# A change to a kernel

A Trainium2 kernel in Tile. Each change is traced through the code before it is run; then its result is given, and at the end why.

## The inputs

From the reference program:

~~~python
D_MODEL = 1024
BATCH = 1
SEQ = 1024
DEPTH = 1
DEC_BATCH = 1
DEC_SEQ = 64
PAST_LEN = 512
CHUNK = 64
Q_BLOCK = 128
NORM_EPS = 1e-6
SSM_D_INNER = 2 * D_MODEL
SSM_HEAD_DIM = 64
SSM_HEADS = SSM_D_INNER // SSM_HEAD_DIM
SSM_GROUPS = 4
SSM_HEADS_PER_GROUP = SSM_HEADS // SSM_GROUPS
SSM_D_STATE = 128
SSM_CONV = 4
SSM_CONV_DIM = SSM_D_INNER + 2 * SSM_GROUPS * SSM_D_STATE
DT_MIN = 1e-3
DT_MAX = 1e-1
ATT_HEADS = 8
ATT_HEAD_DIM = 64
ATT_QK_WIDTH = 2 * ATT_HEADS * ATT_HEAD_DIM
ATT_V_WIDTH = ATT_HEADS * 2 * ATT_HEAD_DIM
ROPE_THETA = 500000.0
ROT_DIM = ATT_HEAD_DIM // 4
D_FF = 2816
FFN_CONV = 3
IN_SIZES = (SSM_D_INNER, SSM_CONV_DIM, SSM_HEADS, ATT_QK_WIDTH, ATT_QK_WIDTH, ATT_V_WIDTH, D_MODEL, D_MODEL)
IN_WIDTH = sum(IN_SIZES)
kernel_name = "hybrid_ssd_diffattn_convffn_stream_step"
~~~

The reference program's inputs, by name, type and shape:

~~~text
x_prompt: float32 [1, 1024, 1024]
x_sample: float32 [1, 64, 1024]
cache_k: float32 [1, 1, 512, 16, 64]
cache_v: float32 [1, 1, 512, 8, 128]
state_ssm: float32 [1, 1, 32, 64, 128]
state_ssm_conv: float32 [1, 1, 3, 3072]
state_ffn_conv: float32 [1, 1, 2, 2816]
norm_mix_w: float32 [1, 1024]
w_in: float32 [1, 1024, 10272]
ssm_conv_w: float32 [1, 4, 3072]
ssm_conv_b: float32 [1, 3072]
ssm_dt_bias: float32 [1, 32]
ssm_a_log: float32 [1, 32]
ssm_d: float32 [1, 32]
ssm_norm_w: float32 [1, 2048]
q_norm_w: float32 [1, 64]
k_norm_w: float32 [1, 64]
lambda_q1: float32 [1, 64]
lambda_k1: float32 [1, 64]
lambda_q2: float32 [1, 64]
lambda_k2: float32 [1, 64]
subln_w: float32 [1, 128]
w_branch_ssm: float32 [1, 2048, 1024]
w_branch_attn: float32 [1, 1024, 1024]
w_out: float32 [1, 1024, 1024]
norm_ffn_w: float32 [1, 1024]
w_up: float32 [1, 1024, 5632]
ffn_conv_w: float32 [1, 3, 2816]
ffn_conv_b: float32 [1, 2816]
w_down: float32 [1, 2816, 1024]
~~~

## The kernel

This version passes the check below. Parts that the changes do not touch are left out, as marked.

~~~python
import math
from itertools import chain
from contextlib import ExitStack
import concourse.bass as bass
import concourse.tile as tile
from concourse import mybir
from concourse._compat import with_exitstack
F32 = mybir.dt.float32
R32 = mybir.dt.float32r
AF = mybir.ActivationFunctionType
ALU = mybir.AluOpType
AX = mybir.AxisListType
PSUM = bass.MemoryType.PSUM
DRAM = bass.MemoryType.DRAM
P = 128
D = 1024
KT = D // P
TP, TS = 1024, 64
T = TP + TS
PAST = 512
WIDE = ((0, 384), (384, 384), (768, 320))
EPS = 1e-6
LAMBDA_INIT = 0.8 - 0.6 * math.exp(0.0)
NEG = -1.0e30
DFF = 2816
FT = DFF // P
NORM = (128, 256, 192, 192, 192, 128)
LN_EXP = "natural_log_exp_and_others"
DOWN = (8, 6, 8)
QW = T // 4
RW = 2 * QW + 4
ROWS = dict(fa=8, fb=8, fu=4, fs=2, fp=2, fh=2)
PARTS = ("b11", "t2", "b21", "t3", "t1", "t4", "b22")
FPADW = 2 + TP + 2 + TS
FCONVW = FPADW - 2
CONV_TILES = 24
B_Q, B_K, B_V, B_Z, B_X, B_G = 0, 8, 16, 20, 36, 60
WMAX = 4 * (256 + 16)
ATT_ORDER = (7, 0, 6, 1, 5, 2, 8, 4, 3)
BG = 8
TURNS = ((0, 1), (2,), (3,), (4,), (5,), (6, 7))
QR = 10
QSQ = 1
BF = 3
NXR = 4
NSQ = 3
QUICK = 400
AT = 4
AHEAD_IN = 100
AHEAD = 100
ZR = 3
LAST = 200
ATT_STEPS = 1.9
SCAN_STEPS = 1.5
BRANCH_AT = 4
def group(g):
    return 16 + g, 20 + g, *range(4 * g, 4 * g + 4)
ORDER = (("g", (15, 14)), ("z", range(4)), ("c", group(0)), ("g", range(13, 7, -1)), ("c", group(1)), ("c", group(2)),
         ("z", range(4, 8)), ("c", group(3)), ("z", range(8, 16)), ("g", range(7, 1, -1)))
O_MIX, O_FFN, O_CW, O_CB, O_SN, O_D = 0, 8, 16, 112, 136, 152
O_QN, O_KN, O_FW, O_FB, O_CS = 168, 176, 184, 250, 272
O_FS, O_DTB, O_AL, O_SUB, O_LAM = 344, 388, 420, 452, 580
N_PRM = 836
@with_exitstack
def hybrid_layer(ctx: ExitStack, tc: tile.TileContext, xT, prm, cst, rope, wvd, win, wbs, wba, wout, wup, wdn,
                 ckT, cv, st0, yT, kT, v, ssm, conv, ffn):
    nc = tc.nc
    V, S, G, PE = nc.vector, nc.scalar, nc.gpsimd, nc.tensor
    act = S.activation
    load = nc.sync.dma_start
    dram = ctx.enter_context(tc.tile_pool(name="dram", bufs=1, space=DRAM))
    cp = ctx.enter_context(tc.tile_pool(name="cp", bufs=1))
    def scratch(name, shape, dt=F32):
        return dram.tile(shape, dt, name=name, tag=name)
# ... lines 75 to 83 left out
    par = cp.tile([P, N_PRM], F32, name="par")
    con = cp.tile([P, 4 * P], F32, name="con")
    ident, ones, tri, blk = (con[:, i * P : (i + 1) * P] for i in range(4))
    eps_t = cp.tile([P, 1], F32, name="eps_t")
    V.memset(eps_t, EPS)
    def col(o):
        return par[:, o : o + 1]
    pm = ctx.enter_context(tc.tile_pool(name="pm", bufs=2, space=PSUM))
    more, at_bank = (None, 0), 0
    def acc(w):
        nonlocal at_bank
        pool, n = more
        at_bank = (at_bank + 1) % (n + 2)
        pool, tag = (pool, "mx") if at_bank < n else (pm, "mm")
        t = pool.tile([P, 512], F32, name=tag, tag=tag)
        return t[:, :w]
    wp = tc.alloc_tile_pool(name="wp", bufs=1, side="right")
    xn_pool = tc.alloc_tile_pool(name="xn", bufs=1, side="right")
    def rows_by_part(name):
        return [[xn_pool.tile([P, KT, w], R32, name=f"{name}_{u}{x}", tag=f"{u}{x}") for u in ("hi", "lo")]
                for x, (c, w) in enumerate(WIDE)]
    xn = rows_by_part("xn")
    extra, turn, ahead, quick = None, 0, AHEAD_IN, QUICK
    def weights(block, k, m, pool=None):
        nonlocal turn
        if pool is None:
            turn = (turn + 1) % 3
        p, b = (pool, 1) if pool is not None else (extra, 1) if extra is not None and turn == 0 else (wp, 2)
        w = p.tile([P, WMAX], F32, name="w_f", tag="w_f", bufs=b)
        hi = p.tile([P, WMAX], R32, name="w_hi", tag="w_hi", bufs=b)
        lo = p.tile([P, WMAX], R32, name="w_lo", tag="w_lo", bufs=b)
        w, hi, lo = (t[:, : k * m].rearrange("p (k m) -> p k m", k=k) for t in (w, hi, lo))
        with tc.high_priority(ahead):
            load(out=w, in_=block.rearrange("p (k m) -> p k m", k=k))
            S.copy(hi, w)
            V.tensor_tensor(out=lo, in0=w, in1=hi, op=ALU.subtract)
        return hi, lo
    def product(ps, terms):
        n = len(terms)
        for i, (a_hi, a_lo, b_hi, b_lo) in enumerate(terms):
            PE.matmul(ps, a_hi, b_hi, start=i == 0, stop=False)
            PE.matmul(ps, a_hi, b_lo, start=False, stop=False)
            PE.matmul(ps, a_lo, b_hi, start=False, stop=i == n - 1)
    def project(block, evac):
        w_hi, w_lo = weights(block, KT, P)
        for (c, w), (hi, lo) in zip(WIDE, xn):
            ps = acc(w)
            product(ps, [(w_hi[:, k], w_lo[:, k], hi[:, k], lo[:, k]) for k in range(KT)])
            with tc.high_priority(quick or ahead):
                evac(ps, c, w)
            yield
    def branch(stage, side, src, wts, gates, adds, out):
        parts = rows_by_part("b")
        for (c, w), (hi, lo) in zip(WIDE, parts):
            for k in range(8):
                if stage is None:
                    for u, t in enumerate((hi, lo)):
                        load(out=t[:, k].bitcast(F32), in_=src[D * u + P * k : D * u + P * (k + 1), c : c + w])
                else:
                    t = stage()[:, :w]
                    load(out=t, in_=src[P * k : P * (k + 1), c : c + w])
                    S.copy(hi[:, k], t)
                    V.tensor_tensor(out=lo[:, k], in0=t, in1=hi[:, k], op=ALU.subtract)
        for ms in TURNS:
            wt = [weights(wts[m], KT, P) for m in ms]
            for (c, w), (hi, lo) in zip(WIDE, parts):
                for m, (w_hi, w_lo) in zip(ms, wt):
                    beside = []
                    for d, r0 in ([(g_sc, gates)] if gates is not None else []) + [(d, 0) for d in adds]:
                        t = side()[:, :w]
                        load(out=t, in_=d[r0 + P * m : r0 + P * (m + 1), c : c + w])
                        beside.append(t)
                    to = beside[0] if beside else side()[:, :w]
                    ps = acc(w)
                    product(ps, [(w_hi[:, k], w_lo[:, k], hi[:, k], lo[:, k]) for k in range(KT)])
                    with tc.high_priority(ahead):
                        if not beside:
                            S.copy(to, ps)
                        elif not adds:
                            V.scalar_tensor_tensor(to, to, 1.0, ps, ALU.add, ALU.mult)
                        else:
                            V.tensor_tensor(out=beside[1], in0=beside[1], in1=ps, op=ALU.add)
                    if adds:
                        V.scalar_tensor_tensor(to, to, 1.0, beside[1], ALU.add, ALU.mult)
                        V.tensor_tensor(out=to, in0=to, in1=beside[2], op=ALU.add)
                    out(m, c, to)
                    yield
    def store(dst):
        return lambda m, c, t: load(out=dst[P * m : P * (m + 1), c : c + t.shape[1]], in_=t)
    def run(gen):
        for _ in gen:
            pass
    def rstd_of(pool, out, mean, w, tag, scale=1.0, top=384, t=None):
        t = t or [pool.tile([P, top], F32, name=f"{tag}{i}", tag=f"{tag}{i}") for i in range(2)]
        u, r = (x[: out.shape[0], :w] for x in t)
        act(u, mean, AF.Ln, bias=eps_t[: out.shape[0]], scale=scale)
        act(r, u, AF.Exp, scale=-0.5)
        act(u, r, AF.Square, scale=math.sqrt(0.5 * scale))
        V.scalar_tensor_tensor(u, mean, EPS / scale, u, ALU.add, ALU.mult)
        V.scalar_tensor_tensor(out, u, -1.5, r, ALU.add, ALU.mult)
    dq = tc.alloc_tile_pool(name="dq", bufs=1)
    nacum, decs = (dq.tile([P, 9, 32], F32, name=n) for n in ("nacum", "decs"))
    dtt = dq.tile([P, 2, 9, 32], F32, name="dtt")
    dt_tok, dtw = dtt[:, 0], dtt[:, 1]
    conv_o = dq.tile([P, CONV_TILES, 6], F32, name="conv_o")
    s1 = ExitStack()
    ps1 = s1.enter_context(tc.tile_pool(name="ps1", bufs=1, space=PSUM))
    more = s1.enter_context(tc.tile_pool(name="psx", bufs=3, space=PSUM)), 3
    def stat(w):
        t = ps1.tile([P, 512], F32, name="st", tag="st", bufs=3)
        return t[:, :w]
    st = tc.alloc_tile_pool(name="st", bufs=1, side="right")
    extra = tc.alloc_tile_pool(name="wx1", bufs=1, side="right")
    first = tc.alloc_tile_pool(name="wx0", bufs=1, side="right")
    with tc.tile_pool(name="nx", bufs=1) as nx:
        S.preload_act_table_set(LN_EXP)
        c = 0
        for x, w in enumerate(NORM):
            xc = nx.tile([P, KT, max(NORM)], F32, name="xc", tag="xc", bufs=3)
            ps = stat(w)
            for k in range(KT):
                load(out=xc[:, k, :w], in_=xT[:, k, c : c + w])
                if x == 0 and k == 3:
                    load(out=con, in_=cst)
            if x == 0:
# ... lines 209 to 211 left out
            for k in range(KT):
                sq = nx.tile([P, max(NORM)], F32, name="nsq", tag="nsq", bufs=NSQ)
                if k % 2:
                    (G if x else V).tensor_tensor(out=sq[:, :w], in0=xc[:, k, :w], in1=xc[:, k, :w], op=ALU.mult)
                else:
                    act(sq[:, :w], xc[:, k, :w], AF.Square)
                PE.matmul(ps, ones, sq[:, :w], start=k == 0, stop=k == KT - 1)
            rs = nx.tile([P, max(NORM)], F32, name="nrs", tag="nrs", bufs=2)
            rstd_of(nx, rs[:, :w], ps, w, "nn", 1.0 / D, max(NORM))
            for k in range(KT):
                xr = nx.tile([P, max(NORM)], F32, name="nxr", tag="nxr", bufs=NXR)
                (G if k % 3 == 2 else V).tensor_tensor(out=xr[:, :w], in0=xc[:, k, :w], in1=rs[:, :w], op=ALU.mult)
                hi, lo = (t[:, k, c % 384 : c % 384 + w] for t in xn[c // 384])
                act(hi, xr[:, :w], AF.Copy, scale=col(O_MIX + k))
                V.scalar_tensor_tensor(lo, xr[:, :w], col(O_MIX + k), hi, ALU.mult, ALU.subtract)
            c += w
    def staged(name):
        return st.tile([P, 384], F32, name=name, tag="zr", bufs=ZR)
    def values(f, dt=None, pools=(None, None)):
        m = 256 if dt is None else 272
        w2 = [weights(win[B_V + 2 * f - 4 + u] if dt is None else wvd[2 * f + u], 4, m, pools[u]) for u in range(2)]
        for i in range(9):
            n = min(P, T - i * P)
# ... lines 235 to 248 left out
    for _ in range(9):
# ... lines 250 to 253 left out
    with tc.tile_pool(name="qk", bufs=1) as qk:
        rp = qk.tile([P, 2, T], F32, name="rp")
        load(out=rp, in_=rope)
        wq8 = qk.tile([P, 8], F32, name="wq8")
        V.tensor_scalar_mul(wq8, par[:, O_QN : O_QN + 8], 0.125)
        def row(name, w=T):
            t = qk.tile([P, T], F32, name=name, tag="qr", bufs=QR)
            return t[:, :w]
        def split_out(src, j, n, to):
            hi = qk.tile([P, T], R32, name="qh", tag="qh", bufs=2)[:, :n]
            lo = qk.tile([P, T], R32, name="ql", tag="ql", bufs=2)[:, :n]
            S.copy(hi, src)
            V.tensor_tensor(out=lo, in0=src, in1=hi, op=ALU.subtract)
            for u, t in enumerate((hi, lo)):
                load(out=to[D * u + P * j : D * u + P * (j + 1), :], in_=t.bitcast(F32))
        def heads(blk0, wcol, to, plain):
            ss = row("ss")
            rows = [row("qr") for _ in range(KT)]
            def block(j):
                r = rows[j]
                def evac(ps, c, w):
                    S.copy(r[:, c : c + w], ps)
                    if j == 0:
                        act(ss[:, c : c + w], ps, AF.Square)
                    else:
                        sq = qk.tile([P, 384], F32, name="qsq", tag="qsq", bufs=QSQ)
                        act(sq[:, :w], ps, AF.Square)
                        V.tensor_tensor(out=ss[:, c : c + w], in0=ss[:, c : c + w], in1=sq[:, :w], op=ALU.add)
                return project(win[blk0 + j], evac)
            tiles = [block(j) for j in range(KT)]
            run(chain(*tiles))
            rs = qk.tile([P, T], F32, name="qrs", tag="qrs")
# ... lines 286 to 289 left out
            def finish(j):
                if plain is not None:
                    load(out=plain[P * j : P * (j + 1), :], in_=rows[j])
                split_out(rows[j], j, T, to)
# ... lines 294 to 298 left out
            for c in (0, T // 2):
                cs = slice(c, c + T // 2)
                t1 = qk.tile([P, T // 2], F32, name="t1", tag="t1")
                t2 = qk.tile([P, T // 2], F32, name="t2", tag="t2")
# ... lines 303 to 311 left out
        def steps():
            small = lambda n: qk.tile([P, 9, 32], F32, name=n, tag=n)
# ... lines 314 to 327 left out
            an = qk.tile([P, 32], F32, name="an")
# ... lines 329 to 359 left out
    more = None, 0
# ... lines 361 to 363 left out
    cv_pool = tc.alloc_tile_pool(name="cv", bufs=1, side="right")
    def gate_tiles(tiles):
        for j in tiles:
            def evac(ps, c, w):
                gt = staged("gt")[:, :w]
                act(gt, ps, AF.Tanh, scale=0.5)
                load(out=g_sc[P * j : P * (j + 1), c : c + w], in_=gt)
            yield from project(win[B_G + j], evac)
    def z_tiles(tiles):
        for j in tiles:
            def evac(ps, c, w):
                zr = staged("zr")[:, :w]
                act(zr, ps, AF.Tanh, scale=0.5)
                V.scalar_tensor_tensor(zr, zr, 1.0, ps, ALU.add, ALU.mult)
                load(out=z_sc[P * j : P * (j + 1), c : c + w], in_=zr)
            yield from project(win[B_Z + j], evac)
    def conv_tiles(tiles):
        for f in tiles:
            tail = None
            def evac(ps, c, w):
                nonlocal tail
                n = min(w, TP - c)
                pre = cv_pool.tile([P, 387], F32, name="pre", tag="pre", bufs=2)
                cc = cv_pool.tile([P, 384], F32, name="cc", tag="cc", bufs=3)
# ... lines 388 to 409 left out
    def stream():
        for kind, which in ORDER:
            yield from {"c": conv_tiles, "z": z_tiles, "g": gate_tiles}[kind](which)
        two = [gate_tiles([j]) for j in (1, 0)]
        for _ in WIDE:
            for u in two:
                yield next(u)
    filler, spare = stream(), 0.0
    def fill(rate):
        nonlocal spare
        spare += rate
        while spare >= 1:
            next(filler, None)
            spare -= 1
    with (tc.tile_pool(name="ak", bufs=1) as ak, tc.tile_pool(name="at", bufs=1) as at,
          tc.tile_pool(name="psc", bufs=1, space=PSUM) as psc, tc.tile_pool(name="psa", bufs=1, space=PSUM) as pa):
        def head_tiles(h):
            def fetch(name, n, b, parts):
                t = ak.tile([P, n], R32, name=name, tag=name, bufs=b)
                for lo, src in parts:
                    load(out=t[lo : lo + src.shape[0]].bitcast(F32), in_=src)
                return t
# ... lines 432 to 438 left out
            v_t = ak.tile([P, 9, P], F32, name="v_t", tag="v_t", bufs=2)
            load(out=v_t[:, :8], in_=v[0:TP, P * h : P * (h + 1)].rearrange("(a p) e -> p a e", p=P))
            load(out=v_t[:TS, 8], in_=v[TP:T, P * h : P * (h + 1)])
            cv_t = ak.tile([P, 4, P], F32, name="cv_t", tag="cv_t", bufs=1)
            load(out=cv_t, in_=cv[:, P * h : P * (h + 1)].rearrange("(a p) e -> p a e", p=P))
            return q_t, kh_t, kl_t, ch_t, cl_t, v_t, cv_t
        def attend(h, i, tiles, o_t, ssq, s0):
# ... lines 446 to 448 left out
            sm = at.tile([P, 2], F32, name="sm", tag="sm", bufs=3)
            mx = at.tile([P, 2], F32, name="mx", tag="mx", bufs=3)
            both = None
            sc = []
            for c in range(2):
                if nk <= 512:
                    if both is None:
                        both = psc.tile([P, 1024], F32, name="sc", tag="sc", bufs=2)
                    ps = both[:, 512 * c : 512 * c + 512]
                else:
                    ps = psc.tile([P, 1024], F32, name="sc", tag="sc", bufs=2)
# ... lines 460 to 480 left out
            for c in range(2):
                p_t = at.tile([P, 1024], F32, name="p_t", tag="p_t", bufs=4)
# ... lines 483 to 491 left out
            for b0 in range(0, nb, 4):
                pt = pa.tile([P, 512], F32, name="pt", tag="pt", bufs=2)
                a4 = at.tile([P, 512], F32, name="a_t", tag="a_t", bufs=AT)
# ... lines 495 to 508 left out
            po = pa.tile([P, 512], F32, name="po", tag="pt", bufs=2)
# ... lines 510 to 521 left out
        def head_out(h, o_t, ssq, s0):
            ms, rs, t0, t1 = (at.tile([P, 9], F32, name=n, tag=n, bufs=2) for n in ("ms", "ors", "on0", "on1"))
# ... lines 524 to 530 left out
            V.tensor_tensor(out=t1, in0=ms, in1=t0, op=ALU.mult)
            V.scalar_tensor_tensor(rs, t1, 1.5, t0, ALU.add, ALU.mult)
            for b0 in range(0, 9, 4):
                pt = pa.tile([P, 512], F32, name="pt2", tag="pt", bufs=2)
                top = min(9, b0 + 4)
                for i in range(b0, top):
                    n = min(P, T - i * P)
                    V.scalar_tensor_tensor(o_t[:n, i], o_t[:n, i], rs[:n, i : i + 1], wsub[:n], ALU.mult, ALU.mult)
                    PE.transpose(pt[:, (i - b0) * P : (i - b0) * P + n], o_t[:n, i], ident[:n, :n])
                w = min(T, top * P) - b0 * P
                hi, lo = (at.tile([P, 512], R32, name=n, tag="a_t", bufs=AT)[:, :w] for n in ("oh", "ol"))
                S.copy(hi, pt[:, :w])
                V.tensor_tensor(out=lo, in0=pt[:, :w], in1=hi, op=ALU.subtract)
                for u, t in enumerate((hi, lo)):
                    load(out=o_sc[D * u + P * h : D * u + P * (h + 1), b0 * P : b0 * P + w], in_=t.bitcast(F32))
        tiles = head_tiles(0)
        lam = at.tile([P, 4], F32, name="lam")
        lt = at.tile([P, 512], F32, name="lt", tag="a_t", bufs=AT)[:, :64]
        wsub = at.tile([P, P], F32, name="wsub")
# ... lines 550 to 555 left out
        nlam = at.tile([P, 1], F32, name="nlam")
        V.tensor_tensor(out=nlam, in0=lam[:, 1:2], in1=lam[:, 0:1], op=ALU.subtract)
        V.tensor_scalar_add(nlam, nlam, -LAMBDA_INIT)
        late = []
        for h in range(8):
            if h:
                tiles = head_tiles(h)
            o_t = at.tile([P, 9, P], F32, name="o_t", tag="o_t", bufs=2)
            ssq = at.tile([P, 9], F32, name="ssq", tag="ssq", bufs=2)
            s0 = at.tile([P, 9], F32, name="s0", tag="s0", bufs=2)
            V.memset(ssq, 1.0)
            V.memset(s0, 1.0)
            last = None
            for x, i in enumerate(ATT_ORDER):
                unit = attend(h, i, tiles, o_t, ssq, s0)
                next(unit)
                if last is not None:
                    run(last)
                last = unit
                for f in late:
                    f()
                late = []
                fill(ATT_STEPS)
            run(last)
            late = [lambda h=h, o=o_t, q=ssq, s=s0: head_out(h, o, q, s)]
        late[0]()
    with (tc.tile_pool(name="sin", bufs=1) as sin, tc.tile_pool(name="sp", bufs=1) as sp,
          tc.tile_pool(name="psi", bufs=1, space=PSUM) as psi, tc.tile_pool(name="pss", bufs=1, space=PSUM) as pss):
        more = psi, 1
        def fetch(g, c, w):
            t = sin.tile([P, 6, 384], F32, name="in", tag="in", bufs=2)
            z = sin.tile([P, 4, 384], F32, name="zin", tag="zin", bufs=2)[:, :, :w]
            four = slice(4 * P * g, 4 * P * (g + 1))
            for u in range(2):
                load(out=t[:, u, :w], in_=x_sc[P * (16 + 4 * u + g) : P * (17 + 4 * u + g), c : c + w])
            for d, src in ((t[:, 2:, :w], x_sc), (z, z_sc)):
                load(out=d, in_=src[four, c : c + w].rearrange("(j p) t -> p j t", p=P))
            return t[:, 0:2], t[:, 2:6], z
        def front(g, ch, o, bx, xs):
            L = P if ch < 8 else TS
            c0, cs = P * ch, slice(o, o + L)
            h8 = slice(8 * g, 8 * g + 8)
            bc = sin.tile([P, 8, P], F32, name="bc", tag="bc", bufs=4)
            load(out=bc[:, :, :L], in_=a_sc[h8, c0 : c0 + L].unsqueeze(0).to_broadcast([P, 8, L]))
            e2 = sp.tile([P, 4, P], F32, name="e2", tag="e2", bufs=3)
# ... lines 601 to 603 left out
            tr = psi.tile([P, 512], F32, name="tr", tag="tr")
            for j in range(4):
                PE.transpose(tr[:L, P * j : P * (j + 1)], xs[:, j, cs], ident)
            cb = psi.tile([P, 512], F32, name="cb", tag="cb")
            PE.transpose(cb[:L, 0:P], bx[:, 0, cs], ident)
            PE.matmul(cb[:L, P : P + L], bx[:, 0, cs], bx[:, 1, cs], start=True, stop=True)
            b_cb = sp.tile([P, 2 * P], F32, name="b_cb", tag="b_cb", bufs=3)
            S.copy(b_cb[:L, : P + L], cb[:L, : P + L])
            xx = sp.tile([P, 2, 8, 64], F32, name="xx", tag="xx", bufs=2)
# ... lines 613 to 620 left out
        def back(g, ch, bx, y, state, start, L, cs, bc, e2, b_cb, xdt, xw):
            h8 = slice(8 * g, 8 * g + 8)
            yi = psi.tile([P, 4, P], F32, name="yi", tag="yi")
# ... lines 624 to 628 left out
            if state is not None:
                ye = pss.tile([P, 4, P], F32, name="ye", tag="ye")
# ... lines 631 to 633 left out
                V.tensor_tensor(out=y[:, :, cs], in0=y[:, :, cs], in1=yi[:, :, :L], op=ALU.add)
            else:
                S.copy(y[:, :, cs], yi[:, :, :L])
            up = pss.tile([P, 512], F32, name="stp", tag="stp")
            PE.matmul(up, b_cb[:L, :P], xw[:L].rearrange("p e q -> p (e q)"), start=True, stop=True)
            new = sp.tile([P, 512], F32, name="state", tag="state", bufs=2)
            if state is None:
                S.copy(new, up)
            else:
                G.tensor_tensor(out=new.rearrange("p (e q) -> p e q", e=8), in0=state.rearrange("p (e q) -> p e q", e=8),
                                in1=decs[:, ch, h8].unsqueeze(2).to_broadcast([P, 8, 64]), op=ALU.mult)
# ... lines 645 to 648 left out
        def gated(g, c, w, xs, zt, y):
            for j in range(4):
                V.scalar_tensor_tensor(y[:, j], xs[:, j, :w], col(O_D + 4 * g + j), y[:, j], ALU.mult, ALU.add)
            G.tensor_tensor(out=y, in0=y, in1=zt, op=ALU.mult)
            act(zt, y, AF.Square)
            G.tensor_tensor(out=zt[:, 0:2], in0=zt[:, 0:2], in1=zt[:, 2:4], op=ALU.add)
            G.tensor_tensor(out=zt[:, 0], in0=zt[:, 0], in1=zt[:, 1], op=ALU.add)
        def normed(g, c, w, xs, zt, y):
            rows = slice(4 * P * g, 4 * P * (g + 1))
            part = lambda d: d[rows, c : c + w].rearrange("(j p) t -> p j t", p=P)
            ps = psi.tile([P, 512], F32, name="gst", tag="cb")[:, :w]
            PE.matmul(ps, ones, zt[:, 0], start=True, stop=True)
            rs = sp.tile([P, 384], F32, name="grs", tag="grs", bufs=2)[:, :w]
            with tc.high_priority(ahead):
                S.copy(rs, ps)
            rstd_of(sp, rs, rs, w, "gn", 0.25 / 512)
            for j in range(4):
                V.scalar_tensor_tensor(y[:, j], y[:, j], col(O_SN + 4 * g + j), rs, ALU.mult, ALU.mult)
            load(out=part(y_sc), in_=y)
        def scan():
            spans = [(g, c, w) for g in range(4) for c, w in WIDE]
            steps = [(i, g, c, w, o) for i, (g, c, w) in enumerate(spans) for o in range(0, w, P)]
            got, due = [fetch(*x) for x in spans[:2]], None
            def begin(i, g, c, w, o):
                return front(g, (c + o) // P, o, *got[i][:2])
            coming = begin(*steps[0])
            for n, (i, g, c, w, o) in enumerate(steps):
                now, coming = coming, begin(*steps[n + 1]) if n + 1 < len(steps) else None
                if c == 0 and o == 0:
                    state = None
                    start = sp.tile([P, 512], F32, name="start", tag="start")
                    load(out=start, in_=st0[:, 512 * g : 512 * (g + 1)])
                yield i
                bx, xs, zt = got[i]
                if o == 0:
                    y = sp.tile([P, 4, 384], F32, name="y", tag="y", bufs=2)
                state = back(g, (c + o) // P, bx, y, state, start, *now)
                if o == 1 * P and due is not None:
                    normed(*due)
                if c + o + P >= min(c + w, T):
# ... lines 689 to 692 left out
                    if i + 2 < len(spans):
                        got.append(fetch(*spans[i + 2]))
                    yield i
            with tc.high_priority(LAST):
                gated(*due)
                normed(*due)
            yield i
        def stage():
            return bs.tile([P, 384], F32, name="b_f", tag="b_f", bufs=BF)
        def side():
            return bs.tile([P, 384], F32, name="b_g", tag="b_g", bufs=BG)
        def branch_tiles():
            nonlocal bs
            cv_pool.release()
            st.release()
            bs = tc.alloc_tile_pool(name="bs", bufs=1, side="right")
            yield from branch(None, side, o_sc, wba, D, (), store(m_sc))
            yield from branch(stage, side, y_sc[:D], wbs[0], None, (), store(n_sc))
        bs, late = None, chain(filler, branch_tiles())
        for i in scan():
            if i == BRANCH_AT and late is not None:
                filler, late = late, None
            fill(SCAN_STEPS)
        load(out=conv, in_=conv_o)
        run(filler)
    more = None, 0
    dq.release()
    units = tc.alloc_tile_pool(name="un", bufs=1)
    def unit(pool, tag):
        return pool.tile([P, 4, QW], R32, name=tag, tag=tag)
    mix = [[[unit(units, f"m{q}{h}{x}") for x in range(2)] for h in range(2)] for q in range(4)]
    def mixed(m, c, t):
        w = t.shape[1]
        for q in range(c // QW, -(-(c + w) // QW)):
            a, b = max(c, QW * q), min(c + w, QW * (q + 1))
            hi, lo = (u[:, m % 4, a - QW * q : b - QW * q] for u in mix[q][m // 4])
            S.copy(hi, t[:, a - c : b - c])
            V.tensor_tensor(out=lo, in0=t[:, a - c : b - c], in1=hi, op=ALU.subtract)
    run(branch(stage, side, y_sc[D:], wbs[1], 0, (n_sc, m_sc), mixed))
    bs.release()
    xn_pool.release()
    beyond = tc.alloc_tile_pool(name="un2", bufs=1, side="right")
    rows = tc.alloc_tile_pool(name="rw", bufs=1)
    psf = ctx.enter_context(tc.tile_pool(name="psf", bufs=1, space=PSUM))
    more = psf, 5
    free = [(beyond, f"n{i}") for i in range(12)] + [(units, f"m{q}{h}{x}") for q in range(4) for h in range(2) for x in range(2)]
    taken = [(n, s) for s, n in ((0, "b11"), (1, "b11"), (0, "b21"), (1, "b21"), (0, "t2"), (0, "t3"), (0, "t1"), (0, "t4"),
                                 (0, "b22"), (1, "t2"), (1, "t3"), (1, "t1"), (1, "t4"), (1, "b22"))]
    home = {at: free[2 * i : 2 * i + 2] for i, at in enumerate(taken)}
    def row(tag, name, dt=F32):
        return rows.tile([P, RW], dt, name=name, tag=tag, bufs=ROWS[tag])
    def couple(t):
        return t[:, : 2 * QW].rearrange("p (a t) -> p a t", a=2)
    def split(hi, lo, src):
        S.copy(hi, src)
        V.tensor_tensor(out=lo, in0=src, in1=hi, op=ALU.subtract)
    x1 = [[] for _ in range(4)]
    sums = [None] * 4
    B = {}
    def output(m, quarters):
        w_hi, w_lo = weights(wout[m], KT, P)
        for q in quarters:
            cs = slice(QW * q, QW * (q + 1))
            if m == 0:
                sums[q] = row("fp", "s1")[:, :QW]
            if m % 2 == 0:
                x1[q].append(couple(row(("fa", "fb")[q % 2], "x1")))
            x = x1[q][m // 2][:, m % 2]
            load(out=x, in_=xT[:, m, cs])
            ps = acc(QW)
            product(ps, [(w_hi[:, k], w_lo[:, k], *(u[:, k % 4] for u in mix[q][k // 4])) for k in range(KT)])
            V.scalar_tensor_tensor(x, ps, 0.5, x, ALU.mult, ALU.add)
            load(out=x1_sc[P * m : P * (m + 1), cs], in_=x)
            if m == 0:
                act(sums[q], x, AF.Square)
            else:
                sq = row("fh", "sq")[:, :QW]
                act(sq, x, AF.Square)
                G.tensor_tensor(out=sums[q], in0=sums[q], in1=sq, op=ALU.add)
    def norm(q):
        ps = psf.tile([P, 512], F32, name="st2", tag="st2")[:, :QW]
        PE.matmul(ps, ones, sums[q], start=True, stop=True)
        rs = rows.tile([P, QW], F32, name="rs", tag="rs", bufs=1)
        rstd_of(rows, rs, ps, QW, "n2", 1.0 / D, t=[row("fu", "n2") for _ in range(2)])
        for k in range(KT):
            x = x1[q][k // 2][:, k % 2]
            V.scalar_tensor_tensor(x, x, col(O_FFN + k), rs, ALU.mult, ALU.mult)
    def part(name, s, src):
        hi, lo = B[name, s] = [unit(*at) for at in home[name, s]]
        for j in range(2):
            js = slice(2 * j, 2 * j + 2)
            split(hi[:, js], lo[:, js], src[j])
    def differences(s, eng):
        b11, b21, b12, b22 = x1[s][:2], x1[s][2:], x1[2 + s][:2], x1[2 + s][2:]
        t2 = [couple(row("fs", "t2")) for _ in range(2)]
        for j in range(2):
            eng.tensor_tensor(out=b11[j], in0=b12[j], in1=b11[j], op=ALU.subtract)
        for j in range(2):
            V.tensor_tensor(out=t2[j], in0=b22[j], in1=b11[j], op=ALU.subtract)
        part("t2", s, t2)
        for j in range(2):
            G.tensor_tensor(out=b12[j], in0=b22[j], in1=b12[j], op=ALU.subtract)
        part("t1", s, b11)
        part("t3", s, b12)
        for j in range(2):
            V.tensor_tensor(out=b21[j], in0=b21[j], in1=t2[j], op=ALU.subtract)
        part("t4", s, b21)
        part("b22", s, b22)
    def left_parts(f):
        a = []
        for r in range(2):
            w = wp.tile([P, WMAX], F32, name="w_f", tag="w_f", bufs=2)
            load(out=w[:, :1024], in_=wup[f + r * FT])
            a += [w[:, :512], w[:, 512:1024]]
        q11, q12, q21, q22 = a
        s1, s2 = (row("fs", n)[:, :512] for n in ("ws1", "ws2"))
        G.tensor_tensor(out=s1, in0=q21, in1=q22, op=ALU.add)
        G.tensor_tensor(out=s2, in0=s1, in1=q11, op=ALU.subtract)
        def own(src):
            hi, lo = (row("fa", n, R32)[:, :512] for n in ("wh", "wl"))
            split(hi, lo, src)
            return hi, lo
        yield own(q11)
        yield own(s2)
        yield own(q12)
        G.tensor_tensor(out=q21, in0=q11, in1=q21, op=ALU.subtract)
        yield own(q21)
        t = [wp.tile([P, WMAX], R32, name=n, tag=n, bufs=2) for n in ("w_hi", "w_lo")]
        for i, src in enumerate((s1, q22)):
            hi, lo = (x[:, 512 * i : 512 * i + 512] for x in t)
            split(hi, lo, src)
            yield hi, lo
        G.tensor_tensor(out=s2, in0=q12, in1=s2, op=ALU.subtract)
        hi, lo = (wp.tile([P, WMAX], R32, name=n, tag=n, bufs=2)[:, :512] for n in ("w_hi", "w_lo"))
        split(hi, lo, s2)
        yield hi, lo
    for m in range(KT):
        output(m, (0, 1))
    for q in range(2):
        norm(q)
        part("b11", q, x1[q][:2])
        part("b21", q, x1[q][2:])
    for m in range(KT):
        output(m, (2,))
    norm(2)
    differences(0, G)
    for m in range(KT):
        output(m, (3,))
    ready = list(left_parts(0))
    norm(3)
    differences(1, V)
    ffn_o = rows.tile([P, FT, 4], F32, name="ffn_o")
    def hidden_row(r):
        name, s = PARTS[r % 14 // 2], r % 2
        hi, lo = (unit(*at) for at in home[name, s])
        for j in range(2):
            t = couple(row("fb", "hr"))
            load(out=t, in_=h_sc[P * r : P * (r + 1), 2 * QW * j : 2 * QW * (j + 1)].rearrange("p (a t) -> p a t", a=2))
            split(hi[:, 2 * j : 2 * j + 2], lo[:, 2 * j : 2 * j + 2], t)
        return [u.rearrange("p a t -> p (a t)") for u in (hi, lo)]
    hid = []
    SIDES = [(p, s) for p in range(7) for s in range(2)]
    FIRST = [(p, s) for p in (0, 2) for s in range(2)] + [(p, s) for s in range(2) for p in (1, 3, 4, 5, 6)]
    for f in range(FT):
        coming, after = left_parts(f + 1) if f + 1 < FT else iter(()), []
        pre = [row("fp", "pre") for _ in range(2)]
        hb = [row("fh", "hb") for _ in range(2)]
        u1, u2 = (couple(row("fu", n)) for n in ("u1", "u2"))
        G.memset(pre[0][:, 0:2], 0.0)
        G.tensor_copy(pre[1][:, 482:484], par[:, O_FS + 2 * f : O_FS + 2 * f + 2])
        banks = {}
        def pile(key, p, s, start):
            if start:
                banks[key, s] = acc(QW)
            ps, w, b = banks[key, s], ready[p], B[PARTS[p], s]
            for k in range(4):
                c = slice(P * k, P * (k + 1))
                for i, (x, y) in enumerate(((0, 0), (0, 1), (1, 0))):
                    PE.matmul(ps, w[x][:, c], b[y][:, k], start=start and k == i == 0, stop=k == 3 and i == 2,
                              skip_group_check=not start)
            return ps
        def gate(h):
            n = 544 + 2 * h
            cc = row("fb", "cc")
            cw = lambda i: col(O_FW + 3 * f + i)
            act(cc[:, :n], pre[h][:, :n], AF.Identity, bias=col(O_FB + f), scale=cw(0))
            for i in range(1, 3):
                V.scalar_tensor_tensor(cc[:, :n], pre[h][:, i : i + n], cw(i), cc[:, :n], ALU.mult, ALU.add)
            act(cc[:, :n], cc[:, :n], AF.Silu)
            return cc
        def put(h, cc):
            for o, d, n in ((0, 0, 544),) if h == 0 else ((0, 0, 480), (480, 482, 64)):
                G.tensor_tensor(out=hb[h][:, o : o + n], in0=hb[h][:, o : o + n], in1=cc[:, d : d + n], op=ALU.mult)
            load(out=h_sc[P * f : P * (f + 1), 544 * h : 544 * (h + 1)], in_=hb[h][:, :544])
        for p, s in FIRST if f == 0 else SIDES:
            qs = slice(QW * s, QW * (s + 1))
            if p == 0:
                S.copy(u1[:, s], pile("a", p, s, True))
            elif p == 1:
                V.tensor_tensor(out=u2[:, s], in0=pile("b", p, s, True), in1=u1[:, s], op=ALU.add)
            elif p == 2:
                S.copy(pre[0][:, 2 + QW * s : 2 + QW * (s + 1)], pile("a", p, s, False))
                if s == 1:
                    G.tensor_copy(pre[1][:, 0:2], pre[0][:, 544:546])
                    cc0 = gate(0)
            elif p == 3:
                V.tensor_tensor(out=u1[:, s], in0=pile("b", p, s, False), in1=u1[:, s], op=ALU.add)
            elif p == 4:
                V.tensor_tensor(out=hb[1][:, qs], in0=pile("c", p, s, True), in1=u1[:, s], op=ALU.add)
            elif p == 5:
                V.tensor_tensor(out=hb[0][:, qs], in0=pile("d", p, s, True), in1=u1[:, s], op=ALU.add)
                if s == 1:
                    put(0, cc0)
            else:
                ps = pile("c", p, s, False)
                for o, d, n in ((0, 2, QW),) if s == 0 else ((0, 2 + QW, 208), (208, 484, 64)):
                    V.tensor_tensor(out=pre[1][:, d : d + n], in0=ps[:, o : o + n], in1=u2[:, s, o : o + n], op=ALU.add)
            if s == 1:
                x = next(coming, None)
                if x is not None:
                    after.append(x)
                if f + 1 == FT and p < 4:
                    hid += [hidden_row(len(hid) + i) for i in range(2)]
        G.tensor_copy(ffn_o[:, f, 0:2], pre[1][:, 480:482])
        G.tensor_copy(ffn_o[:, f, 2:4], pre[1][:, 546:548])
        put(1, gate(1))
        ready = after + list(coming)
    load(out=ffn, in_=ffn_o)
    k0, path = 0, (x1_sc, x2_sc, x3_sc, yT)
    for g, n in enumerate(DOWN):
        while len(hid) < min(FT, k0 + n):
            hid.append(hidden_row(len(hid)))
        for m in range(KT):
            o = 1024 * k0 + P * n * m
            w_hi, w_lo = weights(wdn[:, o : o + P * n], n, P)
            for c, w in WIDE:
                x = row("fa", "xa")[:, :w]
                load(out=x, in_=path[g][P * m : P * (m + 1), c : c + w])
                ps = acc(w)
                product(ps, [(w_hi[:, i], w_lo[:, i], *(u[:, c : c + w] for u in hid[k0 + i])) for i in range(n)])
                V.tensor_tensor(out=x, in0=x, in1=ps, op=ALU.add)
                load(out=path[g + 1][P * m : P * (m + 1), c : c + w], in_=x)
            if g < 2 and len(hid) < FT and (g == 0 and len(hid) < 14 or g == 1):
                hid.append(hidden_row(len(hid)))
        k0 += n
    rows.release()
    beyond.release()
    units.release()
    wp.release()
def pack(inputs):
    import numpy as np
    A = {k: np.asarray(a) for k, a in inputs.items()}
    def blocks(w, m=P):
        k, n = w.shape
        return np.ascontiguousarray(w.reshape(k // P, P, n // m, m).transpose(2, 1, 0, 3).reshape(n // m, P, -1))
    def rows(v):
        return v.reshape(-1, P).T
    w = A["w_in"][0]
    cut = np.cumsum([0, 2048, 3072, 32, 1024, 1024, 1024, 1024, 1024])
    z, xbc, dt, q, k, v, gs, ga = (w[:, a:b] for a, b in zip(cut[:-1], cut[1:]))
    by_dim = lambda x: x.reshape(D, 16, 64).transpose(0, 2, 1).reshape(D, D)
    vb = v.reshape(2, 4, P, 4, 256).transpose(3, 0, 2, 1, 4)
    db = dt.reshape(2, 4, P, 2, 16).transpose(3, 0, 2, 1, 4)
    wvd = np.concatenate([vb[:2], db], 4).reshape(4, P, -1)
    vb = vb[2:].reshape(4, P, 1024)
# ... lines 958 to 960 left out
    for n in DOWN:
        s = wd[P * k0 : P * (k0 + n)].reshape(n, P, 8, P).transpose(1, 2, 0, 3)
        parts.append(s.reshape(P, -1))
        k0 += n
    x = np.concatenate([A["x_prompt"][0], A["x_sample"][0]], 0)
    rep = lambda a: np.broadcast_to(a.reshape(1, -1), (P, a.size))
    hd = lambda a: np.repeat(a.reshape(8, 8).T, 16, axis=0)
    prm = np.concatenate([
        rows(A["norm_mix_w"][0]), rows(A["norm_ffn_w"][0]),
        A["ssm_conv_w"][0].reshape(4, 24, P).transpose(2, 1, 0).reshape(P, 96), rows(A["ssm_conv_b"][0]),
        rows(A["ssm_norm_w"][0]), rows(np.repeat(A["ssm_d"][0], 64)),
        hd(A["q_norm_w"][0]), hd(A["k_norm_w"][0]),
        A["ffn_conv_w"][0].reshape(3, FT, P).transpose(2, 1, 0).reshape(P, 3 * FT), rows(A["ffn_conv_b"][0]),
        A["state_ssm_conv"][0, 0].reshape(3, 24, P).transpose(2, 1, 0).reshape(P, 72),
        A["state_ffn_conv"][0, 0].reshape(2, FT, P).transpose(2, 1, 0).reshape(P, 2 * FT),
        rep(A["ssm_dt_bias"][0]), rep(A["ssm_a_log"][0]), rep(A["subln_w"][0]),
        rep(A["lambda_q1"][0]), rep(A["lambda_k1"][0]), rep(A["lambda_q2"][0]), rep(A["lambda_k2"][0]),
# ... lines 978 to 986 left out
    return {
        "xT": f(x.T.reshape(KT, P, T).transpose(1, 0, 2)), "prm": f(prm), "cst": f(cst), "rope": f(rope),
        "wvd": f(wvd), "win": f(win), "wbs": f(blocks(A["w_branch_ssm"][0]).reshape(8, P, 2, 1024).transpose(2, 0, 1, 3)),
        "wba": f(blocks(A["w_branch_attn"][0])), "wout": f(blocks(A["w_out"][0])), "wup": f(blocks(A["w_up"][0])),
        "wdn": f(np.concatenate(parts, 1)),
        "ckT": f(A["cache_k"][0, 0].transpose(2, 1, 0).reshape(D, PAST)),
# ... lines 993 to 995 left out
_OUTS = [((D, T), "float32"), ((D, T), "float32"), ((T, D), "float32"), ((2, P, 2 * D), "float32"),
         ((P, CONV_TILES, 6), "float32"), ((P, FT, 4), "float32")]
def unpack(got):
    import numpy as np
# ... lines 1000 to 1010 left out
def kernel(**inputs):
    import numpy as _np
    import concourse.bacc as _bacc
    import concourse.tile as _tile
    from concourse import mybir as _mybir
    from concourse.bass_utils import run_bass_kernel_spmd as _run
    nc = _bacc.Bacc("TRN2", target_bir_lowering=False, num_devices=1)
    arrays, args = {}, []
    for name, a in pack(inputs).items():
        arrays[f"in_{name}_dram"] = a
        args.append(nc.dram_tensor(f"in_{name}_dram", a.shape, _mybir.dt.from_np(a.dtype), kind="ExternalInput").ap())
    for i, (shape, dtype) in enumerate(_OUTS):
        dt = _mybir.dt.from_np(_np.dtype(dtype))
        args.append(nc.dram_tensor(f"out_{i}_dram", shape, dt, kind="ExternalOutput").ap())
    with _tile.TileContext(nc, schedule_with_timeline_sim=True) as tc:
# ... lines 1026 to 1029 left out
~~~

## The check

Each version is built for the chip and then run in the instruction-level simulator with its race detector on. The run must end, and the outputs must be finite and agree with the reference within bounds. A version can fail by a data race, a semaphore race, a deadlock, NaN or inf, wrong values, a read of memory that it has not written, or a refusal by the build. The simulator fills memory that was never written with NaN and refuses most reads of bytes that still belong to an earlier tile. Tile gives a tile its slot at its first write; tiles of one tag take their slots in the order in which the code first writes them, while other ready work may be reordered; a deadlock over slots is found when the kernel is built.

## Change 1, to the kernel above

~~~diff
--- before.py
+++ after.py
@@ -28,8 +28,7 @@
 LN_EXP = "natural_log_exp_and_others"
 DOWN = (8, 6, 8)
 QW = T // 4
-RW = 2 * QW + 4
-ROWS = dict(fa=8, fb=8, fu=4, fs=2, fp=2, fh=2)
+ROWS = dict(fa=8, fb=8, fu=4, fs=2, fp=3, fh=2)
 PARTS = ("b11", "t2", "b21", "t3", "t1", "t4", "b22")
 FPADW = 2 + TP + 2 + TS
 FCONVW = FPADW - 2
@@ -734,13 +733,13 @@
     beyond = tc.alloc_tile_pool(name="un2", bufs=1, side="right")
     rows = tc.alloc_tile_pool(name="rw", bufs=1)
     psf = ctx.enter_context(tc.tile_pool(name="psf", bufs=1, space=PSUM))
-    more = psf, 5
+    more = ctx.enter_context(tc.tile_pool(name="psm", bufs=5, space=PSUM)), 5
     free = [(beyond, f"n{i}") for i in range(12)] + [(units, f"m{q}{h}{x}") for q in range(4) for h in range(2) for x in range(2)]
     taken = [(n, s) for s, n in ((0, "b11"), (1, "b11"), (0, "b21"), (1, "b21"), (0, "t2"), (0, "t3"), (0, "t1"), (0, "t4"),
                                  (0, "b22"), (1, "t2"), (1, "t3"), (1, "t1"), (1, "t4"), (1, "b22"))]
     home = {at: free[2 * i : 2 * i + 2] for i, at in enumerate(taken)}
     def row(tag, name, dt=F32):
-        return rows.tile([P, RW], dt, name=name, tag=tag, bufs=ROWS[tag])
+        return rows.tile([P, 2 * QW + 4 * (tag in ("fb", "fp"))], dt, name=name, tag=tag, bufs=ROWS[tag])
     def couple(t):
         return t[:, : 2 * QW].rearrange("p (a t) -> p a t", a=2)
     def split(hi, lo, src):
@@ -749,8 +748,11 @@
     x1 = [[] for _ in range(4)]
     sums = [None] * 4
     B = {}
+    kept = {}
     def output(m, quarters):
-        w_hi, w_lo = weights(wout[m], KT, P)
+        if quarters[0] != 3:
+            kept[m] = weights(wout[m], KT, P)
+        w_hi, w_lo = kept[m]
         for q in quarters:
             cs = slice(QW * q, QW * (q + 1))
             if m == 0:
@@ -772,8 +774,10 @@
     def norm(q):
         ps = psf.tile([P, 512], F32, name="st2", tag="st2")[:, :QW]
         PE.matmul(ps, ones, sums[q], start=True, stop=True)
-        rs = rows.tile([P, QW], F32, name="rs", tag="rs", bufs=1)
-        rstd_of(rows, rs, ps, QW, "n2", 1.0 / D, t=[row("fu", "n2") for _ in range(2)])
+        t = [row("fu", "n2") for _ in range(2)]
+        rs = t[1][:, :QW]
+        rstd_of(rows, rs, ps, QW, "n2", 1.0 / D, t=t)
+        yield
         for k in range(KT):
             x = x1[q][k // 2][:, k % 2]
             V.scalar_tensor_tensor(x, x, col(O_FFN + k), rs, ALU.mult, ALU.mult)
@@ -826,22 +830,28 @@
         hi, lo = (wp.tile([P, WMAX], R32, name=n, tag=n, bufs=2)[:, :512] for n in ("w_hi", "w_lo"))
         split(hi, lo, s2)
         yield hi, lo
+    def first_half():
+        for q in range(2):
+            yield from norm(q)
+            yield
+            part("b11", q, x1[q][:2])
+            yield
+            part("b21", q, x1[q][2:])
+            yield
     for m in range(KT):
         output(m, (0, 1))
-    for q in range(2):
-        norm(q)
-        part("b11", q, x1[q][:2])
-        part("b21", q, x1[q][2:])
-    for m in range(KT):
-        output(m, (2,))
-    norm(2)
+    todo = first_half()
+    for m, qs in *((m, (2, 3)) for m in range(6)), (6, (2,)), (7, (2,)), (6, (3,)), (7, (3,)):
+        output(m, qs)
+        next(todo, None)
+    run(todo)
+    left = {0: list(left_parts(0))}
+    coming = left_parts(1)
+    run(norm(2))
     differences(0, G)
-    for m in range(KT):
-        output(m, (3,))
-    ready = list(left_parts(0))
-    norm(3)
-    differences(1, V)
-    ffn_o = rows.tile([P, FT, 4], F32, name="ffn_o")
+    run(norm(3))
+    differences(1, G)
+    ffn_o = tri[:, : 4 * FT].rearrange("p (f c) -> p f c", c=4)
     def hidden_row(r):
         name, s = PARTS[r % 14 // 2], r % 2
         hi, lo = (unit(*at) for at in home[name, s])
@@ -850,11 +860,7 @@
             load(out=t, in_=h_sc[P * r : P * (r + 1), 2 * QW * j : 2 * QW * (j + 1)].rearrange("p (a t) -> p a t", a=2))
             split(hi[:, 2 * j : 2 * j + 2], lo[:, 2 * j : 2 * j + 2], t)
         return [u.rearrange("p a t -> p (a t)") for u in (hi, lo)]
-    hid = []
-    SIDES = [(p, s) for p in range(7) for s in range(2)]
-    FIRST = [(p, s) for p in (0, 2) for s in range(2)] + [(p, s) for s in range(2) for p in (1, 3, 4, 5, 6)]
-    for f in range(FT):
-        coming, after = left_parts(f + 1) if f + 1 < FT else iter(()), []
+    def pair(f):
         pre = [row("fp", "pre") for _ in range(2)]
         hb = [row("fh", "hb") for _ in range(2)]
         u1, u2 = (couple(row("fu", n)) for n in ("u1", "u2"))
@@ -864,7 +870,7 @@
         def pile(key, p, s, start):
             if start:
                 banks[key, s] = acc(QW)
-            ps, w, b = banks[key, s], ready[p], B[PARTS[p], s]
+            ps, w, b = banks[key, s], left[f][p], B[PARTS[p], s]
             for k in range(4):
                 c = slice(P * k, P * (k + 1))
                 for i, (x, y) in enumerate(((0, 0), (0, 1), (1, 0))):
@@ -884,7 +890,9 @@
             for o, d, n in ((0, 0, 544),) if h == 0 else ((0, 0, 480), (480, 482, 64)):
                 G.tensor_tensor(out=hb[h][:, o : o + n], in0=hb[h][:, o : o + n], in1=cc[:, d : d + n], op=ALU.mult)
             load(out=h_sc[P * f : P * (f + 1), 544 * h : 544 * (h + 1)], in_=hb[h][:, :544])
-        for p, s in FIRST if f == 0 else SIDES:
+        at = yield
+        for _ in range(14):
+            p, s = at
             qs = slice(QW * s, QW * (s + 1))
             if p == 0:
                 S.copy(u1[:, s], pile("a", p, s, True))
@@ -907,16 +915,48 @@
                 ps = pile("c", p, s, False)
                 for o, d, n in ((0, 2, QW),) if s == 0 else ((0, 2 + QW, 208), (208, 484, 64)):
                     V.tensor_tensor(out=pre[1][:, d : d + n], in0=ps[:, o : o + n], in1=u2[:, s, o : o + n], op=ALU.add)
+                if s == 1:
+                    G.tensor_copy(ffn_o[:, f, 0:2], pre[1][:, 480:482])
+                    G.tensor_copy(ffn_o[:, f, 2:4], pre[1][:, 546:548])
+                    put(1, gate(1))
+            at = yield
+    def begun(f):
+        u = pair(f)
+        next(u)
+        return u
+    def more_left(f):
+        x = next(coming, None)
+        if x is not None:
+            left.setdefault(f, []).append(x)
+    hid = []
+    pairs = [begun(0), begun(1)]
+    early = [(p, s) for p in (0, 2) for s in range(2)]
+    rest = [[(p, s) for s in range(2) for p in (1, 3, 4, 5, 6)], [(p, s) for p in (1, 3, 4, 5, 6) for s in range(2)]]
+    for at in early:
+        pairs[0].send(at)
+        if at[1] == 1 and at[0] == 0:
+            more_left(1)
+    for _ in range(2):
+        more_left(1)
+    for at in early:
+        pairs[1].send(at)
+    for i, at in enumerate(rest[0]):
+        pairs[0].send(at)
+        if i >= 6:
+            more_left(1)
+    left[1] += coming
+    for f in range(1, FT):
+        coming = left_parts(f + 1) if f + 1 < FT else iter(())
+        u = pairs[1] if f == 1 else begun(f)
+        for p, s in rest[1] if f == 1 else [(p, s) for p in range(7) for s in range(2)]:
+            u.send((p, s))
             if s == 1:
-                x = next(coming, None)
-                if x is not None:
-                    after.append(x)
+                more_left(f + 1)
                 if f + 1 == FT and p < 4:
                     hid += [hidden_row(len(hid) + i) for i in range(2)]
-        G.tensor_copy(ffn_o[:, f, 0:2], pre[1][:, 480:482])
-        G.tensor_copy(ffn_o[:, f, 2:4], pre[1][:, 546:548])
-        put(1, gate(1))
-        ready = after + list(coming)
+        if f + 1 < FT:
+            left.setdefault(f + 1, []).extend(coming)
+        del left[f]
     load(out=ffn, in_=ffn_o)
     k0, path = 0, (x1_sc, x2_sc, x3_sc, yT)
     for g, n in enumerate(DOWN):
~~~

### Trace

1. The diff, hunk by hunk.
- `RW` goes; `fp` becomes 3.
- `more` becomes a new PSUM pool `psm`, `bufs=5`; `row` widths become 544, or 548 for `fb` and `fp`.
- `output` keeps weights in `kept` and reuses them when `quarters[0] == 3`.
- `norm` becomes a generator; `rs` becomes `t[1][:, :QW]`.
- `first_half` interleaves norm and parts of quarters 0 and 1 with outputs of quarters 2 and 3. `left_parts(0)` moves ahead of `norm(2)`. `differences(1)` uses G. `ffn_o` becomes a view of `tri`.
- The loop body becomes generator `pair(f)`, fed by `send`; weights come from `left[f]`; the tail of each f moves into p == 6, s == 1.
- Pairs 0 and 1 start together; the rest run one by one.

2. PSUM. `pm` has one tag and 2 banks, `psf` now has only `st2` and 1 bank, and `psm` has `mx` with 5. The sum is 8 banks, which the Trainium skill gives per partition. The attention and scan pools closed with their `with` blocks; the close of `s1` is left out, but the later `psc` and `psa` pools already need that room. In the old text `mx` had one slot under `psf`; now five match the 5 in `acc`. Fits.

3. SBUF, in bytes per partition, each tile padded to 32.
- `cp`: 3360 + 2048 + 32 = 5440.
- `wp`: 6 × 4352 = 26112. `units`: 16 × 4352 = 69632. `beyond`: 12 × 4352 = 52224.
- `rows` after: 16 × 2176 + 11 × 2208 = 34816 + 24288 = 59104. Before: 26 × 2208 + 1088 + 352 = 58848.
- Total after: 212512, against about 208 KiB usable. It fits with about 300 to spare, with growth of 256. Lines 75 to 83 are left out and could hold another `cp` tile; the visible sum fits.

4. Widths. `gate(1)` reads `pre[h][:, i : i + n]` up to 2 + 546 = 548: `fp` has 548. `cc[:, :546]` is in `fb`, 548. `hb` ends at 544, u1/u2 and t2 at 544, ws and own at 512, xa at 384. No index passes its tile, and every later use of `row` is printed.

5. `kept`. For m = 0..5 with (2, 3), `quarters[0]` is 2, so weights load anew. Then 6 and 7 load for quarter 2 and are reused for quarter 3. Two sets live at once; `wp` has `bufs=2`, and no `weights` call falls between. That `extra` is None by then is in left-out lines, but `wx1` lies above `st` on the right side and `st` is already released. Right values, enough slots.

6. `norm` in place. In `rstd_of`, u is `t[0]` and r is `t[1]`. The last line becomes out = (u - 1.5) * r with out equal to r. Exact overlap, elementwise, two tensor inputs: the half-split port mode that the Trainium skill warns about for overlapping operands is for single-source ops. r's earlier reader, the Square, precedes. Harmless.

7. `sums` in `fp`: `sums[0]`, `[1]`, `[2]` fill 3 slots, and `output(0, (2, 3))` asks a fourth for `sums[3]`. Does this lock? Slot 0 frees after norm(0)'s matmul, written just afterwards by `next(todo)`. That matmul needs only quarter 0 squares and `st2`, so it is ready work that can go first. `sq` tiles of m = 1, q = 3 may hold one `fh` slot meanwhile, but norm(0) needs none. No cycle.

8. `left_parts(0)` before `differences(0)`: can `fs` and `fa` lock? `fa` holds 4 tiles of `x1[0]` and 4 of `x1[2]`, all 8. `ws1`, `ws2` take both `fs` slots. `own(s2)` needs `fa`; `fa` frees through `differences(0)`, which needs `fs` for t2. It looks circular. However, `ws1` is read by `s2 = s1 - q11` and by the split into the `w_hi` tile, neither of which needs `fa`. So one `fs` slot frees. t2[0] takes it, is split, is read by `b21[0] - t2[0]`, and frees; t2[1] follows. b11, b12, b21 and b22 then split into their homes and release all 8 `fa` slots. The own tiles get them, and `ws2` is released. norm(2) needs neither tag. The suspicion closes.

9. Homes. `b11` and `b21` of both s use n0 to n7 of `beyond`, untouched by `mix`. From (0, "t1") on, homes reuse `m...` tags; each waits for the release of the `mix` tile in its tag, whose readers, the outputs of that tile's quarter, are all written before. Nothing stale.

10. Generator counts. `first_half` yields 8 times for 10 calls with a default. `pair` yields once before and once after each of 14 items, so the fourteenth `send` stops at a yield, without StopIteration. Pair 0 gets 4 + 10, pair 1 4 + 10, later f 14. `more_left(1)` is called 1 + 2 before pair 1's early work, which needs `left[1][0]` and `[2]`: present. Four more calls at i = 6..9 give 7. For f = 1, five calls and then `extend(coming)` fill `left[2]` to 7. `more_left` reads the rebound `coming`.

11. Slots with two pairs open. `fp`: pair 1's `pre[1]` is the fourth tile; it waits for pair 0's `pre[0]`, which is finished by pair 0's early gate and the G copy of columns 544:546, neither depending on pair 1. `fu`: four tiles, four slots. `fh`: pair 1 writes `hb` only in `rest[1]`, after pair 0's `put`s. `fa`: `left[1][2]` needs slots of `left[0][1]` or `[3]`. Those free after p = 1 (s = 1, i = 5) or p = 3 in `rest[0]`, written after pair 1's p = 2, whose matmuls wait. `rest[0]` is ready work; are its banks available?

12. Bank order: a0, a1, a0', a1', b0, c0, d0, then b1 as the eighth, in the tag of a0, already evacuated. With b1 done, `left[0][1]` frees, `left[1][2]` is written, and a0', a1' finish. c1 and d1 then follow in tags whose earlier tiles drain. In the steady loop 8 groups per f pass through 7 banks; c0, held longest, closes at p = 6, before its bank recurs as the next b1. No lock.

13. Values. c opens at p = 4 and accumulates at p = 6 in its own bank, so no other `start` clears its bits. u1 changes at p = 3 after u2 took it at p = 1, in both rest orders. The tail runs at (6, 1), last in every order, when `pre[1]` 0:548 is full: 0:2, 2:274, 274:482, 482:484, 484:548. `put(0)` precedes it. Sound.

14. `ffn_o` takes 88 of `tri`'s 128 columns; later matmuls do not read `tri`. Earlier readers of `tri` are in left-out lines, but Tile orders the writes after them. All 22 × 4 entries are written before the `ffn` store. G touches SBUF only, and `differences(1, G)` is elementwise on the same partitions.

15. Weighing. No fault was found. The riskiest access is t2's first write behind `ws1` and `ws2`; the split of `s1` into `w_hi`, which needs no `fa` slot, closes it. Remaining risk is the margin of about 300 bytes and the builder's ordering. The forecast is a pass.

Verdict before the run: it passes the check (chance of passing: 80 in 100).

### Result

The version passed the check. It also gave the right result on a Trainium2 chip.

## Why change 1 passed

A near version deadlocked:

~~~text
DeadlockException: Deadlock detected!
Tile w_hi_17678 (needed by I-17681, InstTensorCopy from kernel.py::117) is waiting for a slot of tag 'w_hi' (without tag= or offset=, a tile's tag is its name) of pool 'wp' (bufs=2); all of that tag's slots are held by w_hi_17542, w_hi_17610.
Tile w_f_17815 (needed by I-17818, InstDMACopy from kernel.py::116) is waiting for a slot of tag 'w_f' (without tag= or offset=, a tile's tag is its name) of pool 'wp' (bufs=2); all of that tag's slots are held by w_f_17677, w_f_17747.
If the tiles on a line above must be live at the same time, raise bufs= for their tag or give some of them another tag.
[cut]
~~~

From that version to this one:

~~~diff
--- before.py
+++ after.py
@@ -749,8 +749,9 @@
     sums = [None] * 4
     B = {}
-    def output(m, quarters, w=[None] * KT):
-        if w[m] is None:
-            w[m] = weights(wout[m], KT, P)
-        w_hi, w_lo = w[m]
+    kept = {}
+    def output(m, quarters):
+        if quarters[0] != 3:
+            kept[m] = weights(wout[m], KT, P)
+        w_hi, w_lo = kept[m]
         for q in quarters:
             cs = slice(QW * q, QW * (q + 1))
~~~

The easiest place to break was the lifetime of the output weights. `wp` gives `w_f`, `w_hi` and `w_lo` two slots each, and each `wout` block is used in two passes.

The line that keeps it right is `if quarters[0] != 3:`. The (0, 1) pass and every call starting with quarter 2 load anew. `kept[m]` serves a second call only in `(6, (2,)), (7, (2,)), (6, (3,)), (7, (3,))`: two sets, two slots, no `weights` call between.

The near version had `if w[m] is None:`. All eight sets from the first pass stayed wanted until the second, so sets 0 and 1 held both `w_hi` slots. Their last readers, `output(0, (2, 3))` and later, write `acc` banks that come, in the same tags, after those of the blocked first-pass outputs, `output(2, (0, 1))` and those behind it, so they could not go first. That first-write rule is stated with the check.

The message fits: `w_hi_17678` waits for `w_hi_17542` and `w_hi_17610`, evenly spaced and likely m = 2, 0 and 1. `w_f_17677` likely stays held because its copy into `w_hi_17678` cannot run; `w_f_17815` then likely belongs to m = 4.

The `ws1`, `ws2` and `t2` chain also closes, because the split of `s1` needs no `fa` slot.

The trace in hindsight. The forecast was right. Step 5 decided it: it counted the fresh loads for m = 0..5, the two kept sets for 6 and 7, and found no `weights` call between. That is exactly the rule the near version broke, although step 15 ranked the `t2` slots as riskier.

No step that the verdict rests on was found false. In step 12 only the words "held longest" are off: in the steady loop the a, b and c groups each close four items after they open, and the bank count does not need it. Recounts agree: 212512 bytes with about 300 spare, 8 PSUM banks, 8 yields for 10 calls, 14 sends, b1 as the eighth bank.

Steps 2, 3, 5 and 14 rest partly on left-out lines: the close of `s1`, other `cp` tiles, the state of `extra`, and earlier readers of `tri`. The pass settles the space doubt and the slot doubts of steps 7, 8, 11 and 12 for this build; the chip run gave the right result.

To carry over. When a change keeps loaded tiles for a later pass instead of reloading them, count how many sets are live between first and last use against the tag's `bufs`. Check too whether the last reader can run early, or whether its own output tiles queue behind the blocked work.
